# A change to a kernel

A Trainium2 kernel in Tile for eight cores. Each change is traced through the code before it is run; then its result is given, and at the end why.

## The inputs

From the reference program:

~~~python
D_MODEL = 1024
BATCH = 1
SEQ = 1024
DEPTH = 1
GLA_HEADS = 4
GLA_DK = D_MODEL // 2
GLA_DV = D_MODEL
GLA_HK = GLA_DK // GLA_HEADS
GLA_HV = GLA_DV // GLA_HEADS
GLA_RANK = 16
GLA_TAU = 16.0
GLA_CHUNK = 64
SB_HEADS = 8
SB_WIDTH = D_MODEL
SB_HD = SB_WIDTH // SB_HEADS
SB_BLOCK = 128
N_BRANCH = 2
EPS = 1e-6
SPLIT_SIZES = [GLA_DK, GLA_DK, GLA_DV, GLA_DV, GLA_RANK,
               SB_WIDTH, SB_WIDTH, SB_WIDTH, SB_WIDTH, N_BRANCH * D_MODEL]
SPLIT_IDX = [int(v) for v in np.cumsum(SPLIT_SIZES)[:-1]]
IN_COLS = int(sum(SPLIT_SIZES))
kernel_name = "gla_stickbreaking_gated_hybrid"
_drawn_inputs = setup_float32
def setup_float32(seed: int = 0) -> dict:
    key = jax.random.key(0)
    ks = jax.random.split(key, 12)
    f = jnp.float32
    x = jax.random.normal(ks[0], (BATCH, SEQ, D_MODEL), f)
    norm_g = 1.0 + 0.02 * jax.random.normal(ks[1], (D_MODEL,), f)
    w_in = jax.random.normal(ks[2], (D_MODEL, IN_COLS), f) * D_MODEL ** -0.5
    w_dec_up = jax.random.normal(ks[3], (GLA_RANK, GLA_DK), f) * GLA_RANK ** -0.5
    b_dec = 0.1 * jax.random.normal(ks[4], (GLA_DK,), f)
    gla_norm_g = 1.0 + 0.02 * jax.random.normal(ks[5], (GLA_HV,), f)
    w_pa = jax.random.normal(ks[6], (GLA_DV, D_MODEL), f) * GLA_DV ** -0.5
    w_pb = jax.random.normal(ks[7], (SB_WIDTH, D_MODEL), f) * SB_WIDTH ** -0.5
    b_gate = 0.01 * jax.random.normal(ks[8], (N_BRANCH * D_MODEL,), f)
    w_o = jax.random.normal(ks[9], (D_MODEL, D_MODEL), f) * D_MODEL ** -0.5
    final_g = 1.0 + 0.02 * jax.random.normal(ks[10], (D_MODEL,), f)
    return {"x": x, "norm_g": norm_g, "w_in": w_in, "w_dec_up": w_dec_up, "b_dec": b_dec,
            "gla_norm_g": gla_norm_g, "w_pa": w_pa, "w_pb": w_pb, "b_gate": b_gate,
            "w_o": w_o, "final_g": final_g}
def setup_float32(seed=0):
    import zlib
    import numpy as np
    out = dict(_drawn_inputs(seed))
    spreads = {}
    factors = {'norm_g': 3.724, 'b_dec': 4.247, 'gla_norm_g': 23.771, 'b_gate': 27.805, 'final_g': 8.518}
    for name, (base, spread) in spreads.items():
        noise = np.random.default_rng([zlib.crc32(name.encode()), seed]).standard_normal(out[name].shape)
        drawn = base * np.exp(spread * noise) if base else spread * noise
        out[name] = __import__('jax').numpy.asarray(drawn.astype(out[name].dtype))
    for name, factor in factors.items():
        out[name] = (out[name] * factor).astype(out[name].dtype)
    return out
def setup_inputs():
    return {k: jnp.asarray(v).astype(jnp.bfloat16) for k, v in setup_float32(0).items()}
~~~

## The kernel

This version passes the check below. Parts that the changes do not touch are left out, as marked.

~~~python
import contextlib
import math
import numpy as np
import concourse.bass as bass
import concourse.tile as tile
from concourse import mybir
from concourse.libnrt import PhysicalAddress, get_dma_mask_from_physical, logical_to_physical_core_id
AF = mybir.ActivationFunctionType
ALU = mybir.AluOpType
BF = mybir.dt.bfloat16
F32 = mybir.dt.float32
EPS = 1e-6
GROUPS = [list(range(8))]
def input_shard_spec():
    return {}
def rev(ap):
    dims = [list(d) for d in ap.ap]
    step, n = dims[-1]
    dims[-1] = [-step, n]
    return bass.AP(ap.tensor, ap.offset + step * (n - 1), dims)
def engines_for(src, dsts, n):
    used = {}
    load = [0] * 16
    order = sorted(dsts, key=lambda d: bin(get_dma_mask_from_physical(src, d)).count("1"))
    for d in order:
        legal = [e for e in range(16) if get_dma_mask_from_physical(src, d) >> e & 1]
        pick = sorted(legal, key=lambda e: (load[e], e))[:n]
        for e in pick:
            load[e] += 1
        used[d] = sum(1 << e for e in pick)
    return used
def kernel(tc, ins, outs):
    nc = tc.nc
# ... lines 34 to 42 stand in the diff
    def wcols(start, n):
        return w_in[:, bass.ds(start, n)].rearrange("(k p) c -> p k c", p=128)
    with (
        tc.sbuf_pool(name="const", bufs=1) as cp,
        tc.sbuf_pool(name="work", bufs=2) as wk,
# ... lines 48 to 54 stand in the diff
        wsg = cp.tile([128, 8, 128], BF, name="wsg", tag="wsg")
        wgx = cp.tile([128, 8, 128], BF, name="wgx", tag="wgx")
        wgg = cp.tile([128, 8, 128], BF, name="wgg", tag="wgg")
        wn = cp.tile([128, 8, 256], BF, name="wn")
        wrk = cp.tile([128, 8, 16], BF, name="wrk")
        wma = cp.tile([128, 8, 1024], BF, name="wma", tag="wma")
# ... lines 61 to 136 stand in the diff
        gx2 = cp.tile([128, 2, 1024], BF, name="gx2")
        rgla = cp.tile([128, 8, 129], BF, name="rgla")
        rsb = cp.tile([128, 8, 128], BF, name="rsb")
# ... lines 140 to 156 stand in the diff
                accs.append(sqs[0])
                return
            an = wk.tile([128, 1024], BF, name="acc", tag="A", bufs=2)
            nc.vector.tensor_tensor(out=an[:], in0=accs[-1][:], in1=sqs[k][:], op=ALU.add)
            accs.append(an)
        qT = cp.tile([128, 1024], BF, name="qT")
        kT = cp.tile([128, 1024], BF, name="kT")
        for k in range(8):
            sq = wk.tile([128, 1024], BF, name="sq", tag=("sm", "PB")[k % 2])
            nc.scalar.activation(out=sq[:], in_=xall[:, k, :], func=AF.Square)
            sqs.append(sq)
# ... lines 168 to 193 stand in the diff
        nc.gpsimd.tensor_scalar(out=nbdec[:], in0=bdec[:], scalar1=-1.0, scalar2=None, op0=ALU.mult)
# ... lines 195 to 270 stand in the diff
        gngf = cp.tile([128, 1], F32, name="gngf")
# ... lines 272 to 277 stand in the diff
                base = arm.logical - rank
                items = items_of(rank)
                if not items:
                    continue
                phys = [logical_to_physical_core_id(base + d, arm.node_id_4, trn_type="TRN2") for d, _, _ in items]
                masks = engines_for(int(arm) % 128, phys, n)
                sm_ = sem(rank) if callable(sem) else sem
                trs = []
                for (d, o, i), ph in zip(items, phys):
                    pa = PhysicalAddress.from_phys(ph, node_id=arm.node_id_4)
                    trs.append(bass.RemoteDMATransfer(
                        dma_engine_mask=masks[ph], src=bass.Src(i),
                        dst=bass.Dst(o, rid=pa.rid, pnc=pa.pnc, write_sem=sm_.sem)))
                cc.remote_dma_fused(trs)
        send(s_gx, lambda r: [(r & 6, gx2[:, r & 1, :], gx[:]), (r | 1, gx2[:, r & 1, :], gx[:])], 8)
        cc.wait_inc(s_gx, 16, acquire=[gx2[:]], expected_ns=2500)
        def hold(t, after):
            nc.gpsimd.tensor_copy(t, after)
        hold(wma[0:1, 2, 0:1], gx[0:1, 1023:1024])
        for h in range(1, 4):
            big(wma, wm_a, h)
        for h in range(4):
            big(wmb, wm_b, h)
        for h in range(4):
            big(wpa, ins["w_pa"], h)
        sgg = cp.tile([128, 1024], BF, name="sgg")
        ssg = cp.tile([128, 1024], BF, name="ssg")
        def gate_gl(p, g):
            gl = wk.tile([128, 512], BF, name="gl", tag="gl")
            nc.vector.tensor_tensor(out=gl[:], in0=p[:], in1=rbc[:, g * 512:(g + 1) * 512], op=ALU.mult)
            return gl
        def gate_sig(gl):
            sgt = wk.tile([128, 512], BF, name="sgt", tag="sgt")
            nc.scalar.activation(out=sgt[:], in_=gl[:], func=AF.Sigmoid)
            return sgt
        def gate_mul(dst, g, gl, sgt):
            nc.gpsimd.tensor_tensor(out=dst[:, g * 512:(g + 1) * 512], in0=gl[:], in1=sgt[:], op=ALU.mult)
        fillers = []
        def fill(cols):
            while fillers and (cols > 0 or fillers[0][0] == 0):
                c, f = fillers.pop(0)
                f()
                cols -= c
        def fill_gate(w, dst, g):
            box = []
            def one(k):
                if k == 0:
                    box.append(mm_ps())
                nc.tensor.matmul(box[0][:], lhsT=w[:, k, :], rhs=u[:, k, g * 512:(g + 1) * 512],
                                 start=(k == 0), stop=(k == 7))
            def done():
                gl = gate_gl(box[0], g)
                gate_mul(dst, g, gl, gate_sig(gl))
            fillers.extend((512, lambda k=k: one(k)) for k in range(8))
            fillers.append((0, done))
        def fill_rows(w, rhs, q, done):
            box = []
            def one(c):
                if c == 0:
                    box.append(mm_ps())
                blk = (q * 4 + c) & 7
                for k in range(8):
                    nc.tensor.matmul(box[0][:, c * 128:(c + 1) * 128], lhsT=w[:, k, blk * 128:(blk + 1) * 128],
                                     rhs=rhs[:, k, :], start=(k == 0), stop=(k == 7))
            fillers.extend((1024, lambda c=c: one(c)) for c in range(4))
            fillers.append((0, lambda: done(box[0], q)))
        osb = cp.tile([128, 8, 128], BF, name="osb")
        sbst = {}
        PBs = [wk.tile([128, 1025], F32, name="PB", tag="PB") for _ in range(2)]
        for t in PBs:
            nc.gpsimd.memset(t[:, 1024:1025], 1.0)
        def sb_z(i):
            L = (i + 1) * 128
            il = slice(i * 128, (i + 1) * 128)
            sm = wk.tile([128, 1024], F32, name="sm", tag="sm")
            for c0 in range(0, L, 512):
                c1 = min(L, c0 + 512)
                z = tile_ps("z", 2)
                d0 = min(c1, L - 128)
                if d0 > c0:
                    nc.tensor.matmul(z[:, 0:d0 - c0], lhsT=qT[:, il], rhs=kT[:, c0:d0], start=True, stop=True)
                if c1 == L:
                    nc.tensor.matmul(z[:, L - 128 - c0:L - c0], lhsT=qT[:, il], rhs=kT[:, L - 128:L], start=True, stop=False)
                    nc.tensor.matmul(z[:, L - 128 - c0:L - c0], lhsT=ident[:], rhs=zmask[:], start=False, stop=True)
                nc.scalar.activation(out=sm[:, c0:c1], in_=z[:, 0:c1 - c0], func=AF.Sigmoid, scale=rq[:, 1, i:i + 1])
            sbst[i] = sm
        def sb_scan(i):
            L = (i + 1) * 128
            sm = sbst[i]
            nc.vector.tensor_tensor_scan(out=rev(PBs[i % 2][:, 1024 - L:1024]), data0=rev(sm[:, 0:L]), data1=rev(sm[:, 0:L]),
                                         initial=1.0, op0=ALU.mult, op1=ALU.bypass)
        def sb_a(i, m):
            L = (i + 1) * 128
            PB = PBs[i % 2]
            A = wk.tile([128, 1024], BF, name="A", tag="A")
            if m:
                nc.gpsimd.tensor_tensor(out=A[:, L - m:L], in0=PB[:, 1025 - m:1025], in1=PB[:, 1024 - m:1024], op=ALU.subtract)
            if L > m:
                nc.vector.tensor_tensor(out=A[:, 0:L - m], in0=PB[:, 1025 - L:1025 - m], in1=PB[:, 1024 - L:1024 - m], op=ALU.subtract)
            sbst[i] = A
        def sb_t(i):
            A = sbst[i]
            ta = ps.tile([128, 8, 128], BF, tag="gg" if i in (1, 3) else "tp", bufs=2 if i in (1, 3) else 1, name="tp")
            for j in range(i + 1):
                nc.tensor.transpose(ta[:, j, :], A[:, j * 128:(j + 1) * 128], ident[:])
            AT = wk.tile([128, 8, 128], BF, name="AT")
            nc.scalar.activation(out=AT[:, 0:i + 1, :], in_=ta[:, 0:i + 1, :], func=AF.Copy)
            sbst[i] = AT
        ob = {}
        def sb_av(i):
            AT = sbst[i]
            if i % 4 == 3:
                ob[i // 4] = tile_ps("o", 1) if i > 3 else gg_ps()
            po = ob[i // 4]
            c = (i % 4) * 128
            for j in range(i + 1):
                nc.tensor.matmul(po[:, c:c + 128], lhsT=nat[:, j, 0:128], rhs=AT[:, j, :], start=(j == 0), stop=(j == i))
        def sb_o(h):
            nc.vector.tensor_tensor(out=osb[:, h * 4:h * 4 + 4, :], in0=ob[h][:, 0:512].rearrange("p (a t) -> p a t", a=4),
                                    in1=ssg[:, h * 512:(h + 1) * 512].rearrange("p (a t) -> p a t", a=4), op=ALU.mult)
        kt = cp.tile([128, 8, 2, 64], BF, name="kt")
        q2 = cp.tile([128, 8, 2, 64], BF, name="q2")
        kd = cp.tile([128, 8, 2, 64], BF, name="kd")
        qe, ke = gx2[:, 0, :], gx2[:, 1, :]
        ke4 = ke.rearrange("p (a c b) -> p a c b", c=2, b=64)
        qe4 = qe.rearrange("p (a c b) -> p a c b", c=2, b=64)
        ktf = kt[:].rearrange("p a c b -> p (a c b)")
        kdf = kd[:].rearrange("p a c b -> p (a c b)")
        q2f = q2[:].rearrange("p a c b -> p (a c b)")
        ogla = cp.tile([128, 8, 129], BF, name="ogla")
        at = cp.tile([128, 1024], BF, name="at", tag="wsq")
        ktn = cp.tile([128, 7, 128], BF, name="ktn", tag="wsk")
        Sb = cp.tile([128, 7, 128], BF, name="Sb", tag="wgx")
# ... lines 411 to 418 stand in the diff
            nc.scalar.activation(out=kt[:, :, 1, :], in_=ke4[:, :, 1, :], func=AF.Copy)
        def gla_kd():
            for a in hs:
                nc.gpsimd.tensor_tensor(out=kd[:, a], in0=kt[:, a], in1=Po[:, a, :].unsqueeze(2).to_broadcast([128, 4, 2, 64]), op=ALU.mult)
        def gla_q2():
            for a in hs:
                nc.gpsimd.tensor_tensor(out=q2[:, a, 1, :], in0=qe4[:, a, 1, :], in1=Pe[:, a, :].to_broadcast([128, 4, 64]), op=ALU.mult)
            nc.scalar.activation(out=q2[:, :, 0, :], in_=qe4[:, :, 0, :], func=AF.Copy)
        def gla_attn():
            for h in range(2):
                pa = mm_ps()
                for c in range(4):
                    b = h * 4 + c
                    bl = slice(b * 128, (b + 1) * 128)
                    nc.tensor.matmul(pa[:, c * 128:c * 128 + 64], lhsT=ke[:, bl], rhs=qe[:, b * 128:b * 128 + 64], start=True, stop=True)
                    nc.tensor.matmul(pa[:, c * 128 + 64:c * 128 + 128], lhsT=ktf[:, bl], rhs=qe[:, b * 128 + 64:b * 128 + 128], start=True, stop=True)
                nc.vector.tensor_tensor(out=at[:, h * 512:(h + 1) * 512].rearrange("p (b t) -> p b t", b=4), in0=pa[:].rearrange("p (b t) -> p b t", b=4),
                                        in1=cmask[:].unsqueeze(1).to_broadcast([128, 4, 128]), op=ALU.mult)
        def gla_ktn():
            tk = ps.tile([128, 8, 128], BF, tag="tp", bufs=1, name="tp")
            for b in range(7):
                nc.tensor.transpose(tk[:, b, :], kdf[:, b * 128:(b + 1) * 128], ident[:])
            nc.scalar.activation(out=ktn[:], in_=tk[:, 0:7, :], func=AF.Copy)
        def gla_G():
            pG = [gg_ps(), gg_ps()]
            for b in range(7):
                nc.tensor.matmul(pG[b // 4][:, b % 4 * 128:b % 4 * 128 + 128], lhsT=ktn[:, b, :], rhs=nat[:, b, 128:256], start=True, stop=True)
            return pG
        def gla_S(pG):
            for b in range(7):
                Gb = pG[b // 4][:, b % 4 * 128:b % 4 * 128 + 128]
                if b == 0:
                    nc.vector.tensor_copy(Sf[:, 0, :], Gb)
                else:
                    nc.vector.scalar_tensor_tensor(out=Sf[:, b, :], in0=Sf[:, b - 1, :], scalar=PeP[:, b:b + 1],
                                                   in1=Gb, op0=ALU.mult, op1=ALU.add)
                if b == 3:
                    nc.gpsimd.tensor_copy(Sb[:, 0:4, :], Sf[:, 0:4, :])
            nc.gpsimd.tensor_copy(Sb[:, 4:7, :], Sf[:, 4:7, :])
        def gla_out():
            po = [gg_ps(), gg_ps()]
            for b in range(8):
                bl = slice(b * 128, (b + 1) * 128)
                pb = po[b // 4][:, b % 4 * 128:b % 4 * 128 + 128]
                nc.tensor.matmul(pb, lhsT=nat[:, b, 128:256], rhs=at[:, bl], start=True, stop=(b == 0))
                if b > 0:
                    nc.tensor.matmul(pb, lhsT=Sb[:, b - 1, :], rhs=q2f[:, bl], start=False, stop=True)
            for h in range(2):
                hl = slice(h * 512, (h + 1) * 512)
                nc.scalar.activation(out=osq[:, hl], in_=po[h][:], func=AF.Square)
                nc.vector.scalar_tensor_tensor(out=ogla[:, h * 4:h * 4 + 4, 0:128], in0=po[h][:].rearrange("p (b t) -> p b t", b=4),
                                               scalar=gngf[:], in1=sgg[:, hl].rearrange("p (b t) -> p b t", b=4),
                                               op0=ALU.mult, op1=ALU.mult)
        def gla_ss():
            pso = tile_ps("z", 2)
            for b in range(8):
                nc.tensor.matmul(pso[:, b:b + 1], lhsT=osq[:, b * 128:(b + 1) * 128], rhs=ones[:, 0:1], start=True, stop=True)
            nc.vector.tensor_copy(ogla[:, :, 128], pso[:, 0:8])
        gates = cp.tile([128, 16, 128], BF, name="gates", tag="bc")
        def mg_done(p, q):
            for c in range(4):
                blk = q * 4 + c
                nc.scalar.activation(out=gates[:, blk, :], in_=p[:, c * 128:(c + 1) * 128], func=AF.Sigmoid,
# ... lines 482 to 495 stand in the diff
        gl0 = gate_gl(p0, 0)
        sg0 = gate_sig(gl0)
        sb_a(7, 0)
        sb_z(6)
        gla_kd()
        gl1 = gate_gl(p1, 1)
        sg1 = gate_sig(gl1)
        gla_q2()
        gate_mul(sgg, 0, gl0, sg0)
        gate_mul(sgg, 1, gl1, sg1)
        nat2(4)
        sb_t(7)
        sb_scan(6)
        gla_attn()
        sb_z(5)
        nat2(6)
        sb_a(6, 256)
        sb_scan(5)
        gla_ktn()
        fill_gate(wsg, ssg, 1)
        fill_rows(wma, hown, 0, mg_done)
        fill_gate(wsg, ssg, 0)
        fill_rows(wma, hown, 1, mg_done)
        for q in (2, 3):
            fill_rows(wmb, hown, q, mg_done)
        fill(2048)
        sb_t(6)
        pG = gla_G()
        sb_z(4)
        sb_av(7)
        sb_a(5, 128)
        gla_S(pG)
        sb_scan(4)
        sb_a(4, 128)
        fill(1024)
        sb_t(5)
        sb_z(3)
        fill(512)
        sb_av(6)
        sb_scan(3)
        sb_a(3, 128)
        gla_out()
        sb_z(2)
        sb_t(4)
        fill(512)
        sb_av(5)
        sb_scan(2)
        sb_a(2, 0)
        fill(2048)
        sb_z(1)
        sb_t(3)
        gla_ss()
        send(s_gla, lambda r: [(d, rgla[:, r, :], ogla[:, d, :]) for d in range(8)], 2)
        cc.wait_inc(s_gla, 16, acquire=[rgla[:]], expected_ns=2500)
        hold(wpb[0:1, 0, 0:1], ogla[0:1, 7, 128:129])
        for h in range(4):
            big(wpb, ins["w_pb"], h)
        sb_av(4)
        sb_scan(1)
        sb_a(1, 0)
        sb_o(1)
        fill(2048)
        sb_t(2)
        sb_z(0)
        sb_scan(0)
        sb_a(0, 0)
        sb_av(3)
        fill(2048)
        sb_t(1)
        sb_av(2)
        fill(2048)
        sb_t(0)
        sb_av(1)
        fill(2048)
        sb_av(0)
        ss4 = cp.tile([128, 4], F32, name="ss4")
        nc.vector.tensor_reduce(out=ss4[:], in_=rgla[:, :, 128:129].rearrange("p (h c) o -> p h c o", c=2),
                                axis=mybir.AxisListType.XY, op=ALU.add)
        nc.vector.tensor_scalar(out=ss4[:], in0=ss4[:], scalar1=1.0 / 256, scalar2=EPS, op0=ALU.mult, op1=ALU.add)
        rn = cp.tile([128, 4], F32, name="rn")
        nc.gpsimd.tensor_tensor(out=rn[:], in0=ss4[:], in1=neghalf[:, 0:4], op=ALU.pow)
# ... lines 577 to 580 left out
        wo = cp.tile([128, 8, 1024], BF, name="wo", tag="wma")
        send(s_sb, lambda r: [(d, rsb[:, r, :], osb[:, d, :]) for d in range(8)], 2)
        cc.wait_inc(s_sb, 16, acquire=[rsb[:]], expected_ns=2500)
        fill(4096)
        hold(wo[0:1, 0, 0:1], osb[0:1, 0, 0:1])
        for h in range(4):
            big(wo, ins["w_o"], h)
        ld(xown[:], x2d[bass.ds(pid * 128, 128), :])
        ld(fg[:], ins["final_g"][:].partition_broadcast(128))
        prn = tile_ps("z", 2)
        for h4 in range(4):
            for part in range(2):
                nc.tensor.matmul(prn[:, h4 * 128:(h4 + 1) * 128], lhsT=rnh[:, part, h4:h4 + 1].to_broadcast([128, 128]), rhs=ident[:],
# ... lines 594 to 596 left out
        rg4 = rgla[:].rearrange("p (h c) f -> p h c f", c=2)
        for c in range(2):
            nc.vector.tensor_tensor(out=oa[:, :, c, :], in0=rg4[:, :, c, 0:128], in1=prn3, op=ALU.mult)
        fill(1 << 20)
        oa8 = oa[:].rearrange("p h c t -> p (h c) t")
        ya = cp.tile([128, 8, 128], BF, name="ya", tag="ya")
        def ya_done(p, q):
            nc.vector.tensor_tensor(out=ya[:, q * 4:q * 4 + 4, :], in0=p[:].rearrange("p (a t) -> p a t", a=4),
                                    in1=gates[:, q * 4:q * 4 + 4, :], op=ALU.mult)
        mT = cp.tile([128, 8, 128], BF, name="mT", tag="wgg")
        def yb_done(p, q):
            yb = wk.tile([128, 4, 128], BF, name="yb", tag="sgt")
            nc.vector.tensor_tensor(out=yb[:], in0=p[:].rearrange("p (a t) -> p a t", a=4),
                                    in1=gates[:, 8 + q * 4:12 + q * 4, :], op=ALU.mult)
            nc.vector.tensor_tensor(out=mT[:, q * 4:q * 4 + 4, :], in0=yb[:], in1=ya[:, q * 4:q * 4 + 4, :], op=ALU.add)
        for q in range(2):
            fill_rows(wpa, oa8, q, ya_done)
        for q in range(2):
            fill_rows(wpb, rsb, q, yb_done)
        fill(1 << 20)
        nc.scalar.preload_act_table_set("natural_log_exp_and_others")
        fs = cp.tile([128, 2], F32, name="fs")
        sqj = wk.tile([128, 512], BF, name="sqj", tag="sgt")
        p2 = [tile_ps("z", 2) for g in range(2)]
        fb = cp.tile([128, 1], F32, name="fb")
        for g in range(2):
            nc.tensor.matmul(p2[g][:], lhsT=ident[:], rhs=xown[:, g * 512:(g + 1) * 512], start=True, stop=False)
# ... lines 624 to 627 left out
        for g in range(2):
            nc.scalar.activation(out=sqj[:], in_=p2[g][:], func=AF.Square, accum_out=fs[:, g:g + 1])
            if g == 0:
                nc.vector.tensor_scalar(out=fb[:], in0=fs[:, 0:1], scalar1=1.0 / 1024, scalar2=EPS, op0=ALU.mult, op1=ALU.add)
        frs = cp.tile([128, 1], F32, name="frs")
        nc.scalar.activation(out=frs[:], in_=fs[:, 1:2], func=AF.Ln, scale=1.0 / 1024, bias=fb[:])
        nc.scalar.activation(out=frs[:], in_=frs[:], func=AF.Exp, scale=-0.5)
        yo = cp.tile([128, 1024], BF, name="yo", tag="wsg")
        o3 = out[0].rearrange("(r p) f -> p r f", p=128)
        NP = 4
        W = 1024 // NP
        for g in range(NP):
            sl = slice(g * W, (g + 1) * W)
            nc.vector.scalar_tensor_tensor(out=yo[:, sl], in0=p2[g // 2][:, g % 2 * 256:g % 2 * 256 + 256], scalar=frs[:], in1=fg[:, sl], op0=ALU.mult, op1=ALU.mult)
            send(s_y[g], lambda r: [(0, yall[:, r, sl], yo[:, sl])] if r else [], 8)
        with tc.If(pid == 0):
            nc.sync.dma_start(out=o3[:, 0, :], in_=yo[:])
            for g in range(NP):
                sl = slice(g * W, (g + 1) * W)
                cc.wait_inc(s_y[g], 56, acquire=[yall[:, 1:8, sl]])
                nc.sync.dma_start(out=o3[:, 1:8, sl], in_=yall[:, 1:8, sl])
~~~

## The check

Each version is built for the chip and then run in the instruction-level simulator with its race detector on. The run must end, and the outputs must be finite and agree with the reference within bounds. A version can fail by a data race, a semaphore race, a deadlock, NaN or inf, wrong values, a read of memory that it has not written, or a refusal by the build. The simulator fills memory that was never written with NaN and refuses most reads of bytes that still belong to an earlier tile. Tile gives a tile its slot at its first write; tiles of one tag take their slots in the order in which the code first writes them, while other ready work may be reordered; a deadlock over slots is found when the kernel is built.

## Change 1, to the kernel above

~~~diff
--- before.py
+++ after.py
@@ -34,9 +34,6 @@
     x, w_in = ins["x"], ins["w_in"]
     out = outs[0]
     x2d = x[0]
-    pid = nc.partition_id()
-    hid = nc.s_assert_within(pid >> 1, 0, 3, skip_runtime_bounds_check_because="partition id is below 8")
-    par = pid & 1
     OFF_GQ, OFF_GV, OFF_GG, OFF_RK = 0, 1024, 2048, 3072
     OFF_SQ, OFF_SK, OFF_SV, OFF_SG, OFF_M = 3088, 4112, 5136, 6160, 7184
     SC = 128.0 ** -0.5
@@ -48,7 +45,6 @@
         tc.psum_pool(name="ps", bufs=1) as ps,
         contextlib.ExitStack() as es,
     ):
-        nc.scalar.preload_act_table_set("natural_log_exp_and_others")
         xall = cp.tile([128, 8, 1024], BF, name="xall", tag="big")
         wsq = cp.tile([128, 8, 128], BF, name="wsq", tag="wsq")
         wsk = cp.tile([128, 8, 128], BF, name="wsk", tag="wsk")
@@ -61,76 +57,13 @@
         wmb = cp.tile([128, 8, 1024], BF, name="wmb")
         wpa = cp.tile([128, 8, 1024], BF, name="wpa")
         wpb = cp.tile([128, 8, 1024], BF, name="wpb")
-        gn = cp.tile([128, 8], BF, name="gn")
+        gn8 = cp.tile([8, 128], BF, name="gn8")
         gng = cp.tile([128, 1], BF, name="gng")
         bdec = cp.tile([128, 1], BF, name="bdec")
         bgate = cp.tile([128, 16], BF, name="bgate")
         fg = cp.tile([128, 1024], BF, name="fg")
         wdec = cp.tile([16, 128], BF, name="wdec")
         xown = cp.tile([128, 1024], BF, name="xown")
-        def ld(out_, in_):
-            nc.sync.dma_start(out=out_, in_=in_)
-        def xt_load(k):
-            nc.sync.dma_start_transpose(out=xall[:, k, :], in_=x2d[:, k * 128:(k + 1) * 128])
-        def whalf(w, off, h):
-            nc.scalar.dma_start(out=w[:, h * 4:h * 4 + 4, :], in_=w_in[h * 512:h * 512 + 512, bass.ds(pid * 128 + off, 128)]
-                                .rearrange("(k p) c -> p k c", p=128))
-        table = np.zeros((2, 128, 2), np.float32)
-        table[0, :, 0], table[0, :, 1] = -1.0 / 16, math.log(SC)
-        table[1, :, 0], table[1, :, 1] = 1.0 / 16, 0.0
-        esl = cp.tile([128, 2], F32, name="esl")
-        nc.scalar.dma_start(out=gn[:], in_=ins["norm_g"][:].rearrange("(k p) -> p k", p=128))
-        xt_load(0)
-        whalf(wsq, OFF_SQ, 0)
-        whalf(wsk, OFF_SK, 0)
-        xt_load(1)
-        xt_load(2)
-        whalf(wsq, OFF_SQ, 1)
-        xt_load(3)
-        whalf(wsk, OFF_SK, 1)
-        for k in range(4, 8):
-            xt_load(k)
-        ld(wrk[:], wcols(OFF_RK, 16))
-        ld(wdec[:], ins["w_dec_up"][:, bass.ds(hid * 128, 128)])
-        ld(bdec[:], ins["b_dec"][bass.ds(hid * 128, 128)].unsqueeze(1))
-        ld(wn[:, :, 0:128], wcols(pid * 128 + OFF_SV, 128))
-        ld(wn[:, :, 128:256], wcols(pid * 128 + OFF_GV, 128))
-        ld(esl[:], nc.inline_tensor(table, name="esltab")[bass.ds(par, 1)].rearrange("a p c -> (a p) c"))
-        ld(wgx[:], wcols(hid * 128 + par * 512 + OFF_GQ, 128))
-        ld(wsg[:], wcols(pid * 128 + OFF_SG, 128))
-        ld(wgg[:], wcols(pid * 128 + OFF_GG, 128))
-        ld(gng[:], ins["gla_norm_g"][bass.ds(par * 128, 128)].unsqueeze(1))
-        ld(bgate[:], ins["b_gate"][:].rearrange("(b p) -> p b", p=128))
-        def big(dst, src2d, h):
-            ld(dst[:, h * 2:h * 2 + 2, :], src2d[h * 256:h * 256 + 256, :].rearrange("(k p) c -> p k c", p=128))
-        wm_a, wm_b = w_in[:, OFF_M:OFF_M + 1024], w_in[:, OFF_M + 1024:OFF_M + 2048]
-        big(wma, wm_a, 0)
-        ident = cp.tile([128, 128], BF, name="ident")
-        cmask = cp.tile([128, 128], F32, name="cmask")
-        zmask = cp.tile([128, 128], BF, name="zmask")
-        ones = cp.tile([128, 128], BF, name="ones")
-        neghalf = cp.tile([128, 8], F32, name="neghalf")
-        epsb = cp.tile([128, 1], F32, name="epsb")
-        scmask = cp.tile([128, 16, 64], BF, name="scmask")
-        nc.gpsimd.memset(ones[:], 1.0)
-        nc.gpsimd.memset(epsb[:], EPS)
-        nc.gpsimd.memset(ident[:], 0.0)
-        nc.gpsimd.affine_select(out=ident[:], in_=ident[:], compare_op=ALU.not_equal, fill=1.0,
-                                base=0, pattern=[[-1, 128]], channel_multiplier=1)
-        nc.gpsimd.memset(zmask[:], 0.0)
-        nc.gpsimd.affine_select(out=zmask[:], in_=zmask[:], compare_op=ALU.is_gt, fill=-30000.0,
-                                base=0, pattern=[[-1, 128]], channel_multiplier=1)
-        nc.gpsimd.memset(scmask[:], 1.0)
-        nc.gpsimd.memset(scmask[:, :, 0:1], 0.0)
-        nc.gpsimd.memset(cmask[:], 1.0)
-        nc.gpsimd.affine_select(out=cmask[:], in_=cmask[:], compare_op=ALU.is_ge, fill=0.0,
-                                base=0, pattern=[[1, 128]], channel_multiplier=-1)
-        nc.gpsimd.memset(neghalf[:], -0.5)
-        gnf = cp.tile([128, 8], F32, name="gnf")
-        def tile_ps(tag, bufs):
-            return ps.tile([128, 512], F32, tag=tag, bufs=bufs, name=tag)
-        def mm_ps():
-            return tile_ps("mm", 2)
         u = cp.tile([128, 8, 1024], BF, name="u")
         nat = cp.tile([128, 8, 256], BF, name="nat")
         gx = cp.tile([128, 1024], BF, name="gx", tag="gx")
@@ -140,17 +73,84 @@
         yall = cp.tile([128, 8, 1024], BF, name="yall", tag="big")
         cc = es.enter_context(tc.collective(replica_groups=GROUPS, shared_outs=[gx2[:], rgla[:], rsb[:], yall[:]], sems=7))
         s_gx, s_gla, s_sb, *s_y = cc.sems
-        es.enter_context(tc.manual_schedule(engines={mybir.EngineType.SP}))
         es.enter_context(tc.manual_schedule(engines={
-            mybir.EngineType.PE, mybir.EngineType.Activation, mybir.EngineType.DVE, mybir.EngineType.Pool}))
+            mybir.EngineType.SP, mybir.EngineType.PE, mybir.EngineType.Activation, mybir.EngineType.DVE, mybir.EngineType.Pool}))
+        nc.scalar.preload_act_table_set("natural_log_exp_and_others")
+        def ld(out_, in_):
+            nc.sync.dma_start(out=out_, in_=in_)
+        for k in range(8):
+            nc.sync.dma_start_transpose(out=xall[:, k, :], in_=x2d[:, k * 128:(k + 1) * 128])
+        nc.gpsimd.dma_start(out=gn8[:], in_=ins["norm_g"][:].rearrange("(k p) -> k p", p=128))
+        ident = cp.tile([128, 128], BF, name="ident")
+        nc.gpsimd.memset(ident[:], 0.0)
+        nc.gpsimd.affine_select(out=ident[:], in_=ident[:], compare_op=ALU.not_equal, fill=1.0,
+                                base=0, pattern=[[-1, 128]], channel_multiplier=1)
+        pp = nc.gpsimd.partition_id()
+        def whalf(w, col, h):
+            nc.gpsimd.dma_start(out=w[:, h * 4:h * 4 + 4, :], in_=w_in[h * 512:h * 512 + 512, bass.ds(col, 128)]
+                                .rearrange("(k p) c -> p k c", p=128))
+        for h in range(2):
+            whalf(wsq, pp * 128 + OFF_SQ, h)
+            whalf(wsk, pp * 128 + OFF_SK, h)
+            whalf(wgx, (pp >> 1) * 128 + (pp & 1) * 512 + OFF_GQ, h)
+        pid = nc.partition_id()
+        hid = nc.s_assert_within(pid >> 1, 0, 3, skip_runtime_bounds_check_because="partition id is below 8")
+        par = pid & 1
+        table = np.zeros((2, 128, 2), np.float32)
+        table[0, :, 0], table[0, :, 1] = -1.0 / 16, math.log(SC)
+        table[1, :, 0], table[1, :, 1] = 1.0 / 16, 0.0
+        esl = cp.tile([128, 2], F32, name="esl")
+        ld(wrk[:], wcols(OFF_RK, 16))
+        ld(wdec[:], ins["w_dec_up"][:, bass.ds(hid * 128, 128)])
+        ld(bdec[:], ins["b_dec"][bass.ds(hid * 128, 128)].unsqueeze(1))
+        ld(wn[:, :, 0:128], wcols(pid * 128 + OFF_SV, 128))
+        ld(wn[:, :, 128:256], wcols(pid * 128 + OFF_GV, 128))
+        ld(esl[:], nc.inline_tensor(table, name="esltab")[bass.ds(par, 1)].rearrange("a p c -> (a p) c"))
+        ld(wgg[:], wcols(pid * 128 + OFF_GG, 128))
+        ld(wsg[:], wcols(pid * 128 + OFF_SG, 128))
+        ld(gng[:], ins["gla_norm_g"][bass.ds(par * 128, 128)].unsqueeze(1))
+        ld(bgate[:], ins["b_gate"][:].rearrange("(b p) -> p b", p=128))
+        def big(dst, src2d, h):
+            ld(dst[:, h * 2:h * 2 + 2, :], src2d[h * 256:h * 256 + 256, :].rearrange("(k p) c -> p k c", p=128))
+        wm_a, wm_b = w_in[:, OFF_M:OFF_M + 1024], w_in[:, OFF_M + 1024:OFF_M + 2048]
+        big(wma, wm_a, 0)
+        cmask = cp.tile([128, 128], F32, name="cmask")
+        zmask = cp.tile([128, 128], BF, name="zmask")
+        ones = cp.tile([128, 128], BF, name="ones")
+        neghalf = cp.tile([128, 8], F32, name="neghalf")
+        epsb = cp.tile([128, 1], F32, name="epsb")
+        scmask = cp.tile([128, 16, 64], BF, name="scmask")
+        nc.gpsimd.memset(ones[:], 1.0)
+        nc.gpsimd.memset(epsb[:], EPS)
+        nc.gpsimd.memset(scmask[:], 1.0)
+        nc.gpsimd.memset(scmask[:, :, 0:1], 0.0)
+        nc.gpsimd.memset(zmask[:], 0.0)
+        nc.gpsimd.affine_select(out=zmask[:], in_=zmask[:], compare_op=ALU.is_gt, fill=-30000.0,
+                                base=0, pattern=[[-1, 128]], channel_multiplier=1)
+        nc.gpsimd.memset(cmask[:], 1.0)
+        nc.gpsimd.affine_select(out=cmask[:], in_=cmask[:], compare_op=ALU.is_ge, fill=0.0,
+                                base=0, pattern=[[1, 128]], channel_multiplier=-1)
+        nc.gpsimd.memset(neghalf[:], -0.5)
+        def tile_ps(tag, bufs=None):
+            return ps.tile([128, 512], F32, tag=tag, bufs=bufs or {"mm": 2, "z": 2, "tp": 1, "o": 1, "gg": 2}[tag], name=tag)
+        def mm_ps():
+            return tile_ps("mm", 2)
+        def gg_ps():
+            return tile_ps("gg", 2)
         warm = wk.tile([128, 512], BF, name="warm", tag="gl")
         nc.vector.memset(warm[:], 0.0)
         pw = tile_ps("tp", 1)
-        for _ in range(9):
+        for _ in range(4):
             nc.tensor.matmul(pw[:], lhsT=warm[:, 0:128], rhs=warm[:], start=True, stop=True)
-        nc.vector.tensor_copy(gnf[:], gn[:])
+        gnf = cp.tile([128, 8], F32, name="gnf")
+        pgn = ps.tile([128, 8], BF, tag="gg", bufs=2, name="pgn")
+        nc.tensor.transpose(pgn[:], gn8[:], ident[0:8, 0:8])
+        for _ in range(4):
+            nc.tensor.matmul(pw[:], lhsT=warm[:, 0:128], rhs=warm[:], start=True, stop=True)
+        nc.vector.tensor_copy(gnf[:], pgn[:])
         pq = [mm_ps() for g in range(2)]
-        pk = [tile_ps("z", 2) for g in range(2)]
+        pk = [tile_ps("z") for g in range(2)]
+        pgx = [tile_ps(t) for t in ("tp", "o")]
         sqs, accs = [], []
         def add_sq(k):
             if k == 0:
@@ -168,26 +168,25 @@
             nc.vector.tensor_scalar(out=u[:, k, :], in0=xall[:, k, :], scalar1=gnf[:, k:k + 1], scalar2=None, op0=ALU.mult)
             if k > 0:
                 add_sq(k - 1)
-            for w, p in ((wsq, pq), (wsk, pk)):
+            for w, p in ((wsq, pq), (wsk, pk), (wgx, pgx)):
                 for g in range(2):
                     nc.tensor.matmul(p[g][:], lhsT=w[:, k, :], rhs=u[:, k, g * 512:(g + 1) * 512],
                                      start=(k == 0), stop=(k == 7))
-        nc.vector.tensor_copy(qT[:, 0:512], pq[0][:])
         add_sq(7)
         acc = accs[-1]
-        nc.vector.tensor_copy(qT[:, 512:1024], pq[1][:])
-        prk = tile_ps("o", 1)
-        for i in range(8):
-            for k in range(8):
-                nc.tensor.matmul(prk[:, i * 16:(i + 1) * 16], lhsT=u[:, k, i * 128:(i + 1) * 128], rhs=wrk[:, k, :],
-                                 start=(k == 0), stop=(k == 7))
-        pss = tile_ps("gg", 2)
+        for g in range(2):
+            nc.vector.tensor_copy(qT[:, g * 512:(g + 1) * 512], pq[g][:])
+        pss = gg_ps()
         for i in range(8):
             nc.tensor.matmul(pss[:, i:i + 1], lhsT=acc[:, i * 128:(i + 1) * 128], rhs=ones[:, 0:1], start=True, stop=True)
         rcol = cp.tile([128, 8], F32, name="rcol")
         nc.scalar.activation(out=rcol[:], in_=pss[:, 0:8], func=AF.Ln, scale=1.0 / 1024, bias=epsb[:])
         nc.scalar.activation(out=rcol[:], in_=rcol[:], func=AF.Exp, scale=-0.5)
-        nc.scalar.preload_act_table_set("softplus")
+        prk = gg_ps()
+        for i in range(8):
+            for k in range(8):
+                nc.tensor.matmul(prk[:, i * 16:(i + 1) * 16], lhsT=u[:, k, i * 128:(i + 1) * 128], rhs=wrk[:, k, :],
+                                 start=(k == 0), stop=(k == 7))
         rq = cp.tile([128, 2, 8], F32, name="rq")
         nc.gpsimd.tensor_scalar(out=rq[:, 1, :], in0=rcol[:], scalar1=-SC, scalar2=None, op0=ALU.mult)
         nbdec = cp.tile([128, 1], F32, name="nbdec")
@@ -195,76 +194,83 @@
         rkn = cp.tile([128, 8, 16], BF, name="rkn")
         nc.vector.tensor_tensor(out=rkn[:], in0=prk[:, 0:128].rearrange("p (a b) -> p a b", a=8),
                                 in1=rcol[:].unsqueeze(2).to_broadcast([128, 8, 16]), op=ALU.mult)
-        def nat_mm(i):
-            pn = mm_ps()
-            for k in range(8):
-                nc.tensor.matmul(pn[:, 0:256], lhsT=u[:, k, i * 128:(i + 1) * 128], rhs=wn[:, k, :],
-                                 start=(k == 0), stop=(k == 7))
-            return pn
-        def nat_ev(i, pn):
-            nc.vector.tensor_scalar(out=nat[:, i, :], in0=pn[:, 0:256], scalar1=rcol[:, i:i + 1], scalar2=None, op0=ALU.mult)
-        pn0 = nat_mm(0)
+        def nat_mm(i, p):
+            for j in (i, i + 1):
+                for k in range(8):
+                    nc.tensor.matmul(p[:, (j - i) * 256:(j - i) * 256 + 256], lhsT=u[:, k, j * 128:(j + 1) * 128], rhs=wn[:, k, :],
+                                     start=(k == 0), stop=(k == 7))
+        def nat_ev(j, p, eng):
+            pj = p[:, (j & 1) * 256:(j & 1) * 256 + 256]
+            if eng is nc.vector:
+                nc.vector.tensor_scalar(out=nat[:, j, :], in0=pj, scalar1=rcol[:, j:j + 1], scalar2=None, op0=ALU.mult)
+            else:
+                nc.scalar.activation(out=nat[:, j, :], in_=pj, func=AF.Copy, scale=rcol[:, j:j + 1])
+        rbc = cp.tile([128, 1024], F32, name="rbc")
+        rbl = cp.tile([128, 1024], F32, name="rbl", tag="f4")
+        pbs = []
+        for g in range(2):
+            pb = gg_ps()
+            nc.tensor.matmul(pb[:], lhsT=ones[:], rhs=acc[:, g * 512:(g + 1) * 512], start=True, stop=True)
+            pbs.append(pb)
+        pn0 = mm_ps()
+        nat_mm(0, pn0)
+        for g in range(2):
+            sl = slice(g * 512, (g + 1) * 512)
+            nc.scalar.activation(out=rbl[:, sl], in_=pbs[g][:], func=AF.Ln, scale=1.0 / 1024, bias=epsb[:])
+        for g in range(2):
+            sl = slice(g * 512, (g + 1) * 512)
+            nc.scalar.activation(out=rbc[:, sl], in_=rbl[:, sl], func=AF.Exp, scale=-0.5)
+        nc.scalar.preload_act_table_set("softplus")
         rkT = cp.tile([16, 1024], BF, name="rkT")
-        tpr = ps.tile([128, 8, 128], BF, tag="tp", bufs=1, name="tp")
+        tpr = ps.tile([128, 8, 128], BF, tag="gg", bufs=2, name="tpr")
         for i in range(8):
             nc.tensor.transpose(tpr[0:16, i, :], rkn[:, i, :], ident[:])
         nc.vector.tensor_copy(rkT[:], tpr[0:16, :, :].rearrange("p a b -> p (a b)"))
-        nat_ev(0, pn0)
-        pn1 = nat_mm(1)
+        nat_ev(0, pn0, nc.vector)
+        nat_ev(1, pn0, nc.vector)
         sp = cp.tile([128, 1024], F32, name="sp", tag="sp")
-        for g in range(2):
-            pd = tile_ps(("tp", "o")[g], 1)
+        pds = []
+        for g in range(2):
+            pd = gg_ps()
             nc.tensor.matmul(pd[:], lhsT=wdec[:], rhs=rkT[:, g * 512:(g + 1) * 512], start=True, stop=True)
+            pds.append(pd)
             nc.scalar.activation(out=sp[:, g * 512:(g + 1) * 512], in_=pd[:], func=AF.Softplus,
                                  bias=nbdec[:], scale=-1.0)
         nc.scalar.preload_act_table_set("natural_log_exp_and_others")
-        nat_ev(1, pn1)
-        pbs = []
-        for g in range(2):
-            pb = tile_ps("gg", 2)
-            nc.tensor.matmul(pb[:], lhsT=ones[:], rhs=acc[:, g * 512:(g + 1) * 512], start=True, stop=True)
-            pbs.append(pb)
-        pn2 = nat_mm(2)
+        pn2 = mm_ps()
+        nat_mm(2, pn2)
+        for g in range(2):
+            sl = slice(g * 512, (g + 1) * 512)
+            nc.vector.tensor_tensor(out=kT[:, sl], in0=pk[g][:], in1=rbc[:, sl], op=ALU.mult)
         bc = cp.tile([128, 16, 64], F32, name="bc", tag="bc")
         bcf = bc[:].rearrange("p a b -> p (a b)")
-        nc.vector.tensor_tensor_scan(out=bcf, data0=scmask[:].rearrange("p a b -> p (a b)"), data1=sp[:],
-                                     initial=0.0, op0=ALU.mult, op1=ALU.add)
-        rbc = cp.tile([128, 1024], F32, name="rbc")
-        rbl = cp.tile([128, 1024], F32, name="rbl", tag="f4")
+        scf = scmask[:].rearrange("p a b -> p (a b)")
+        pgs = wk.tile([128, 1024], F32, name="pgs", tag="sm")
         for g in range(2):
             sl = slice(g * 512, (g + 1) * 512)
-            nc.scalar.activation(out=rbl[:, sl], in_=pbs[g][:], func=AF.Ln, scale=1.0 / 1024, bias=epsb[:])
+            nc.vector.tensor_tensor(out=pgs[:, sl], in0=pgx[g][:], in1=rbc[:, sl], op=ALU.mult)
         for g in range(2):
             sl = slice(g * 512, (g + 1) * 512)
-            nc.scalar.activation(out=rbc[:, sl], in_=rbl[:, sl], func=AF.Exp, scale=-0.5)
-        nat_ev(2, pn2)
-        pn3 = nat_mm(3)
-        nat_ev(3, pn3)
+            nc.vector.tensor_tensor_scan(out=bcf[:, sl], data0=scf[:, sl], data1=sp[:, sl],
+                                         initial=0.0, op0=ALU.mult, op1=ALU.add)
         def proj(w, g, tag="mm"):
-            p = tile_ps(tag, 2 if tag == "mm" else 1)
+            p = tile_ps(tag)
             for k in range(8):
                 nc.tensor.matmul(p[:], lhsT=w[:, k, :], rhs=u[:, k, g * 512:(g + 1) * 512],
                                  start=(k == 0), stop=(k == 7))
             return p
-        pgx = [proj(wgx, g, ("tp", "o")[g]) for g in range(2)]
-        for g in range(2):
-            sl = slice(g * 512, (g + 1) * 512)
-            nc.vector.tensor_tensor(out=kT[:, sl], in0=pk[g][:], in1=rbc[:, sl], op=ALU.mult)
+        p0 = proj(wgg, 0)
+        nat_ev(2, pn2, nc.vector)
+        nat_ev(3, pn2, nc.vector)
         E = cp.tile([128, 1024], F32, name="E", tag="f4")
-        rE = cp.tile([128, 1024], F32, name="rE", tag="sp")
         Pl = cp.tile([128, 8, 2], F32, name="Pl")
-        nc.scalar.activation(out=Pl[:], in_=bc[:, :, 63].rearrange("p (a c) -> p a c", c=2), func=AF.Exp, scale=-1.0 / 16)
         for g in range(2):
             sl = slice(g * 512, (g + 1) * 512)
             nc.scalar.activation(out=E[:, sl], in_=bcf[:, sl], func=AF.Exp, scale=esl[:, 0:1], bias=esl[:, 1:2])
-        for g in range(2):
-            sl = slice(g * 512, (g + 1) * 512)
-            nc.vector.tensor_tensor(out=rE[:, sl], in0=E[:, sl], in1=rbc[:, sl], op=ALU.mult)
-            nc.vector.tensor_tensor(out=gx[:, sl], in0=pgx[g][:], in1=rE[:, sl], op=ALU.mult)
+            nc.vector.tensor_tensor(out=gx[:, sl], in0=pgs[:, sl], in1=E[:, sl], op=ALU.mult)
+        nc.scalar.activation(out=Pl[:], in_=bc[:, :, 63].rearrange("p (a c) -> p a c", c=2), func=AF.Exp, scale=-1.0 / 16)
         nc.scalar.preload_act_table_set("sigmoid_and_others")
         Pe, Po = Pl[:, :, 0:1], Pl[:, :, 1:2]
-        PeP = cp.tile([128, 8], F32, name="PeP")
-        nc.gpsimd.tensor_tensor(out=PeP[:], in0=Pl[:, :, 0], in1=Pl[:, :, 1], op=ALU.mult)
         hown = cp.tile([128, 8, 128], BF, name="hown")
         own = bass.ds(pid * 128, 128)
         nc.gpsimd.tensor_tensor(out=hown[:], in0=u[:, :, own], in1=rbc[:, own].unsqueeze(1).to_broadcast([128, 8, 128]), op=ALU.mult)
@@ -272,6 +278,8 @@
         nc.gpsimd.tensor_copy(gngf[:], gng[:])
         bgf = cp.tile([128, 16], F32, name="bgf")
         nc.gpsimd.tensor_copy(bgf[:], bgate[:])
+        PeP = cp.tile([128, 8], F32, name="PeP")
+        nc.gpsimd.tensor_tensor(out=PeP[:], in0=Pl[:, :, 0], in1=Pl[:, :, 1], op=ALU.mult)
         def send(sem, items_of, n):
             for arm in tc.SwitchCoreId([mybir.EngineType.Pool], n=128):
                 rank = arm.logical % 8
@@ -411,8 +419,6 @@
         Sf = cp.tile([128, 7, 128], F32, name="Sf", tag="sp")
         osq = cp.tile([128, 1024], BF, name="osq", tag="gx")
         hs = [slice(0, 4), slice(4, 8)]
-        def gg_ps():
-            return tile_ps("gg", 2)
         def gla_kt():
             for a in hs:
                 nc.gpsimd.tensor_tensor(out=kt[:, a, 0, :], in0=ke4[:, a, 0, :], in1=Pe[:, a, :].to_broadcast([128, 4, 64]), op=ALU.mult)
@@ -482,14 +488,10 @@
                                      bias=bgf[:, blk:blk + 1])
         def nat2(i):
             p = gg_ps()
+            nat_mm(i, p)
             for j in (i, i + 1):
-                for k in range(8):
-                    nc.tensor.matmul(p[:, (j - i) * 256:(j - i) * 256 + 256], lhsT=u[:, k, j * 128:(j + 1) * 128], rhs=wn[:, k, :],
-                                     start=(k == 0), stop=(k == 7))
-            for j in (i, i + 1):
-                nc.scalar.activation(out=nat[:, j, :], in_=p[:, (j - i) * 256:(j - i) * 256 + 256], func=AF.Copy, scale=rcol[:, j:j + 1])
+                nat_ev(j, p, nc.scalar)
         sb_z(7)
-        p0 = proj(wgg, 0)
         p1 = proj(wgg, 1)
         sb_scan(7)
         gla_kt()
~~~

### Trace

1. The hunks, in order.
 - 34: removes `pid`, `hid`, `par` from the top.
 - 48: drops the early table preload.
 - 61: `gn` [128,8] becomes `gn8` [8,128]. Loads, masks, `ld`, `big`, `tile_ps` and `mm_ps` leave this place.
 - 140: one manual schedule covers SP, PE, Activation, DVE and Pool. Loads and constants are rebuilt inside it. `wsq`, `wsk` and `wgx` load from Pool. `gg_ps` moves up, `pgn` appears (tag gg), `pgx` takes tp and o early.
 - 168: `wgx` joins the projection loop; `pss` and `prk` use gg.
 - 195: `nat_mm` packs two blocks in a bank; `rbl`/`rbc` come earlier; `tpr` and `pd` use gg; `pgs` uses tag sm; the scan is split; `rE` goes; `p0` comes earlier.
 - 272: `PeP` moves later.
 - 411 and 482: the old `gg_ps` goes; `nat2` reuses the helpers.

2. Names. `wcols` uses only `w_in`, which stays at the top. Its first call with an id is `ld(wn[:, :, 0:128], wcols(pid * 128 + OFF_SV, 128))`, after the new `pid = nc.partition_id()`. `ident` is built before `pgn`, `ones` before `pss`, and `gg_ps` is defined before its first use. `big`, `wm_a` and `wm_b` are still defined for the later loads. Nothing is left undefined.

3. Pool's own id. `pp = nc.gpsimd.partition_id()` feeds `(pp >> 1) * 128 + (pp & 1) * 512 + OFF_GQ`. Core 0 gets 0, core 3 gets 128+512=640, core 7 gets 384+512=896, and columns 896..1023 are the last of K. This equals `hid * 128 + par * 512`. Does the missing assertion allow an overrun? Even if the builder bounded the shift loosely by 7, 896+512+128 is below 9232 columns. Closed by the width of `w_in`.

4. Pool DMAs. `gn8[k,p] = norm_g[k*128+p]`, so the transpose gives `gnf[p,k]`, what the old strided load gave. Source and destination are bf16, so there is no cast. The only transposing DMAs printed go on SP; the Trainium skill on DMA forbids two transposing streams, and plain Pool loads beside one are allowed. Each `whalf` gives w[:, h*4:h*4+4, :] 512 rows of 256 bytes, and h=0,1 fill all eight k.

5. The `pgn` transpose: input [8,128], identity [8,8], output [128,8] bf16 in PSUM. The Trainium skill on PSUM says 2-byte transposes write in pairs; eight columns at unit step are four aligned words. DVE reads it into fp32 SBUF, which is legal.

6. PSUM slots: mm 2 + z 2 + tp 1 + o 1 + gg 2 = 8 banks. Tag gg in order:
 - `pgn` slot 0, read by `gnf`.
 - `pss` slot 1, read by the Ln into `rcol`.
 - `prk` slot 0, read by `rkn`.
 - `pb0` slot 1 after that Ln; `pb1` slot 0 after `rkn`.
 - `tpr` slot 1 after `rbl` half 0.
 - `pd0` slot 0 after `rbl` half 1; `pd1` slot 1 after the `rkT` copy.
 - `nat2(4)` after Softplus half 0.
 
 Does PE stop at `pb1`? `rkn` needs `prk` and `rcol`, both earlier on PE or Activation, and DVE has the `u` multiplies, the adds and the `qT` copies before it. No cycle.

7. Tag mm: `pq0`, `pq1`, `pn0` (after the first `qT` copy), `pn2` (after the second), `p0` (after `nat_ev(1)`), `p1` (after `nat_ev(3)`). On DVE `nat_ev(0)` and `nat_ev(1)` precede the `sp` scan and need `pn0` and `rcol`. `nat_ev(2)` follows the scan, and the scan needs `pd`, which PE issues before `pn2`. `p0` is held until `gl0 = gate_gl(p0, 0)`, and only `p1` takes mm meanwhile. Closed.

8. Tags tp, o, z: `pw` is unread and its last matmul precedes `pgx[0]` on PE. `pgs` reads both `pgx` before `sb_t(7)` wants tp. `kT` reads both `pk` before `sb_z(7)` wants z. Every projection group has one start at k=0 and a stop at k=7. In `nat_mm` the second 256 columns start after the first group has stopped; `start` clears bits, not data, so block one survives.

9. SBUF tag sm: `sq` k=0,2,4,6 uses two slots; `sq4` waits for `sq0`, which `add_sq(1)` reads at k=2 on DVE. `pgs` then follows `sq4`, `sb_z(7)` follows `sq6`, and `sb_z(6)` waits for `gx`, which is earlier on DVE and does not need `sb_z`. `acc` is read by `pss` and `pbs` before `A` reuses its tag. `E` follows `rbl` in f4 after the Exp into `rbc`. `Sf` follows `sp`.

10. Values. `pgs = pgx*rbc` and `gx = pgs*E` equal `pgx*(E*rbc)`, all fp32 before the last store. The scan halves start at column 512 = 8*64, where `scmask` is 0, so `initial=0.0` matches the carried form. `Pl` is read by `PeP` and `gla_kt` after it is written. `nat` blocks 0..3 come from `pn0` and `pn2`, 4..7 from `nat2`. Same result.

11. Tag big, one slot: `xall` and `yall`. `cc = es.enter_context(tc.collective(... shared_outs=[gx2[:], rgla[:], rsb[:], yall[:]], sems=7))` now precedes the first `xall` write; previously the loads came first. Would the entry claim `yall`'s slot, leaving `xall` waiting for the final sends? Slots are given at first write, and the printed writes of `yall` are the `send(s_y[g], ...)` transfers, long after the last `xall` read in the u loop. If the entry itself counted as a write, the build would find a deadlock. No printed line shows that, so the question stays open as a risk only.

12. Remote safety for `yall`: a peer sends `yo` after receiving `rsb` from core 0. Core 0 sends that after its `u` and its squares were computed, hence after its reads of `xall`. The chain closes the overwrite.

13. Queue cycles. SP starts with the transposes and needs no result. Pool issues its loads before `rq` waits for `rcol`, and `nbdec` waits for an SP load that depends on nothing later. Activation does Ln, Exp, Softplus, then `E`, in the order in which PE and DVE supply them.

14. Weighing. Slots, values and operands close. The riskiest new access is the first write of `xall` after the collective naming `yall` has been entered; it is covered by the late sends being `yall`'s first printed write. A slot deadlock is the one serious alternative. The forecast is a pass, with moderate confidence.

Verdict before the run: it passes the check (chance of passing: 60 in 100).

### Result

The version deadlocked.

~~~text
concourse.bass_interp.DeadlockException: Deadlock detected!
Tile xall_103 (needed by I-135, InstDmaTransposeAnt from kernel.py::82) is waiting for a slot of tag 'big' of pool 'const' (bufs=1); all of that tag's slots are held by yall_128.
If the tiles on a line above must be live at the same time, raise bufs= for their tag or give some of them another tag.
Core 0, ins I-136, InstDmaTransposeAnt from kernel.py::82 deadlocked waiting for instruction I-135, InstDmaTransposeAnt from kernel.py::82 to start in instruction I-136
Core 0, ins I-137, InstDmaTransposeAnt from kernel.py::82 deadlocked waiting for instruction I-136, InstDmaTransposeAnt from kernel.py::82 to start in instruction I-137
Core 0, ins I-162, InstTensorLoad from kernel.py::96 deadlocked waiting for instruction I-142, InstDmaTransposeAnt from kernel.py::82 to start in instruction I-162
Core 0, ins I-165, InstDMACopy from kernel.py::80 deadlocked waiting for instruction I-162, InstTensorLoad from kernel.py::96 to start in instruction I-165
Core 0, ins I-166, InstDMACopy from kernel.py::
~~~

## Trying a fix

Step 11 named this fault and left it open. The message settles it: `yall_128` holds the only slot of tag `big` when `xall_103` needs it at I-135, the first transposing load. Entering `tc.collective` before those loads claims it. The message is cut at its end.

~~~diff
--- before.py
+++ after.py
@@ -72,9 +72,4 @@
         rsb = cp.tile([128, 8, 128], BF, name="rsb")
         yall = cp.tile([128, 8, 1024], BF, name="yall", tag="big")
-        cc = es.enter_context(tc.collective(replica_groups=GROUPS, shared_outs=[gx2[:], rgla[:], rsb[:], yall[:]], sems=7))
-        s_gx, s_gla, s_sb, *s_y = cc.sems
-        es.enter_context(tc.manual_schedule(engines={
-            mybir.EngineType.SP, mybir.EngineType.PE, mybir.EngineType.Activation, mybir.EngineType.DVE, mybir.EngineType.Pool}))
-        nc.scalar.preload_act_table_set("natural_log_exp_and_others")
         def ld(out_, in_):
             nc.sync.dma_start(out=out_, in_=in_)
@@ -94,4 +89,9 @@
             whalf(wsk, pp * 128 + OFF_SK, h)
             whalf(wgx, (pp >> 1) * 128 + (pp & 1) * 512 + OFF_GQ, h)
+        cc = es.enter_context(tc.collective(replica_groups=GROUPS, shared_outs=[gx2[:], rgla[:], rsb[:], yall[:]], sems=7))
+        s_gx, s_gla, s_sb, *s_y = cc.sems
+        es.enter_context(tc.manual_schedule(engines={
+            mybir.EngineType.SP, mybir.EngineType.PE, mybir.EngineType.Activation, mybir.EngineType.DVE, mybir.EngineType.Pool}))
+        nc.scalar.preload_act_table_set("natural_log_exp_and_others")
         pid = nc.partition_id()
         hid = nc.s_assert_within(pid >> 1, 0, 3, skip_runtime_bounds_check_because="partition id is below 8")
~~~

The eight transposes now write `xall` before the collective is entered, so `yall` comes second in tag `big`, as in the passing kernel. If the entry holds Pool until `xall` is free, `ident`, `gn8` and the weight loads already precede it, so `gnf` and the `u` loop can finish. The early loads leave the manual schedule, and no bytes are added. A fault that the deadlock hid remains the main risk. Chance of passing: 77 in 100.

The patched version passed the check.

The pass confirms the slot order: with the eight transposes ahead of the entry, `xall` and `yall` share tag `big` in turn. The patch cures the fault; the patched version was not run on a chip. It gives up part of the change: the transposes, `gn8`, `ident` and the six `whalf` loads leave the joint manual schedule. That `manual_schedule` had to move along with the entry is not proven.

## Why change 1 failed

Tiles of one tag take their slots in the order in which the code first writes them, and for a tile in `shared_outs` the entry of the collective counts as a claim. The section on the check gives the first half; the failed build, read with the code, gives the second. Before the change, the `xt_load` calls stood before the entry, so `yall` followed the last read of `xall`.

On a chip. The build stops while the instructions are being ordered, so no program exists and nothing reaches a chip.

The trace in hindsight. Step 11 went wrong. It named the cycle, then left it as "a risk only", because "the printed writes of `yall` are the `send(s_y[g], ...)` transfers". That assumed that listing `yall[:]` in `shared_outs` does not make the tile live. The sends address `yall` as a remote destination on another core, so the local slot has to be fixed before peers write to it, and the entry is the line that hands those buffers over. The step had also noted that "previously the loads came first", but did not take that order as the protection it was.

Step 13, "SP starts with the transposes and needs no result", misses that the first transpose needs a slot, which comes free only after the work that reads `xall`. Step 12 argues about overwriting at the end and does not touch the slot order. Step 14 carries the error on: "Slots, values and operands close" is false for tag `big`, and the first write of `xall` is not "covered by the late sends". It weighed the deadlock but ranked it below a pass. The message, which names the holder of the slot, and the pass of the patched version together show that the order of entry and loads decided the result.

To carry over. When a change moves loads past the entry of a collective, check whether a tile in `shared_outs` shares a one-slot tag with a tile that those loads first write; the entry can take the slot, so the earlier-lived tile must be written before it, or the two tiles need separate slots where the memory allows it.
